# A change to a kernel

A Trainium2 kernel in raw Bass. Each change is traced through the code before it is run; then its result is given, and at the end why.

## The inputs

From the reference program:

~~~python
D_MODEL = 1024
BATCH = 1
SEQ = 128
DEPTH = 4
DEC_BATCH = 1
DEC_SEQ = 128
PAST_LEN = 128
GRID_W = 64
N_MIXERS = 3
N_DN = (DEPTH + 2) // 3
N_SC = (DEPTH + 1) // 3
N_NA = DEPTH // 3
N_DENSE = (DEPTH + 1) // 2
N_MOE = DEPTH // 2
DN_DK = 128
DN_DV = 128
DN_HEADS = D_MODEL // DN_DK
DN_CONV = 3
DN_CHUNK = 64
SC_CONV = 3
NA_HD = 64
NA_HEADS = D_MODEL // NA_HD
WIN_H = 8
WIN_W = 16
NA_QB = WIN_W
NA_KB = 2 * WIN_W
D_FF = 2816
N_EXPERTS = 8
TOP_K = 2
D_FF_EXPERT = 1408
EPS = 1e-6
NEG_INF = -1e30
kernel_name = "hybrid_diffusion_trunk_step"
~~~

The reference program's inputs, by name, type and shape:

~~~text
x_prompt: float32 [1, 128, 1024]
x_sample: float32 [1, 128, 1024]
state_dn: float32 [1, 2, 2, 8, 128, 128]
cache_na_k: float32 [1, 1, 16, 128, 64]
cache_na_v: float32 [1, 1, 16, 128, 64]
c: float32 [1, 1024]
c_ctx: float32 [1024]
ada_w: float32 [4, 1024, 6144]
ada_b: float32 [4, 6144]
norm_mix: float32 [4, 1024]
norm_ffn: float32 [4, 1024]
dn_w_in: float32 [2, 1024, 4096]
dn_w_ab: float32 [2, 1024, 32]
dn_conv: float32 [2, 3, 3072]
dn_a_log: float32 [2, 2, 8]
dn_dt_bias: float32 [2, 2, 8]
dn_norm: float32 [2, 128]
dn_w_out: float32 [2, 1024, 1024]
sc_w_in: float32 [1, 1024, 3072]
sc_conv: float32 [1, 3, 1024]
sc_w_out: float32 [1, 1024, 1024]
na_w_qkv: float32 [1, 1024, 3072]
na_q_norm: float32 [1, 64]
na_k_norm: float32 [1, 64]
na_rpb: float32 [1, 16, 15, 31]
na_w_out: float32 [1, 1024, 1024]
ff_w_gu: float32 [2, 1024, 5632]
ff_w_down: float32 [2, 2816, 1024]
moe_router: float32 [2, 1024, 8]
moe_w_gu: float32 [2, 8, 1024, 2816]
moe_w_down: float32 [2, 8, 1408, 1024]
~~~

## The kernel

This version passes the check below. Parts that the changes do not touch are left out, as marked.

~~~python
from contextlib import ExitStack
import numpy as np
import concourse.bass as bass
from concourse import mybir
ALU = mybir.AluOpType
ACT = mybir.ActivationFunctionType
AX = mybir.AxisListType
F32 = mybir.dt.float32
P = 128
DM = 1024
KC = DM // P
T = 128
NT = 2 * T
DEPTH = 4
H = 8
NH = 16
HD = 64
DFF, DFE, NE, TOP_K = 2816, 1408, 8, 2
N_PAR = 12 + 8 + 3 + 4 + 2
GRID_W, WIN_H, WIN_W = 64, 8, 16
EPS = 1e-6
NEG = -1e30
SLOTS = 11
SLOT = 3072
SCR = 3
LEV = 6
KIND = ["dn", "sc", "na", "dn"]
C_ID, C_ONE, C_TF, C_TB, C_BLK, C_NAM, C_LEV = 0, 128, 256, 384, 512, 640, 768
C_RK = C_LEV + LEV * 2 * P
NCONST = C_RK + NE * NE
# ... lines 31 to 49 left out
class Plan:
    def __init__(self):
        self.first, self.slot, self.before, self.arrived = [], [], [], []
        self.scratch, self.scratch_before = {}, {}
        holder, landed, ptr, held, k = [None] * SLOTS, [0] * SLOTS, 0, [], 0
        def add(n, dmas):
            nonlocal ptr
            for _ in range(n):
                while ptr in held:
                    ptr = (ptr + 1) % SLOTS
                landed[ptr] += 16 * dmas
                self.slot.append(ptr)
                self.before.append(holder[ptr])
                self.arrived.append(landed[ptr])
                holder[ptr] = ("unit", len(self.slot) - 1)
                ptr = (ptr + 1) % SLOTS
# ... lines 66 to 78 left out
                k += 1
            held = []
            f["ffn"] = len(self.slot)
            add(SLOTS * (2 if l % 2 == 0 else NE), 3)
            self.first.append(f)
PLAN = Plan()
DN_LAYERS = [l for l in range(DEPTH) if KIND[l] == "dn"]
def trunk(nc, a, outs):
    y_p, y_s, new_dn, new_k, new_v = outs
    with ExitStack() as ctx:
        def sb(name, shape):
            return ctx.enter_context(nc.sbuf_tensor(name, shape, F32))
        def sem(name):
            return ctx.enter_context(nc.semaphore(name))
        ring = sb("ring", [P, SLOTS, SLOT])
        xT = sb("xT", [P, KC, NT])
        hT = sb("hT", [P, KC, NT])
        cst = sb("cst", [P, NCONST])
        par = sb("par", [P, 9, P])
        mod = sb("mod", [P, 6 * KC, 2])
        gsc = sb("gsc", [P, 2, KC, 2])
        csil = sb("csil", [P, 2, KC])
        eps = sb("eps", [P, 1])
        rstd = sb("rstd", [P, NT])
        work = sb("work", [P, 10240])
        wab = sb("wab", [P, KC, 32])
        rout = sb("rout", [P, KC, NE])
        arow = sb("arow", [P, 32])
        sm = sb("sm", [P, 24, 32])
        ps = ctx.enter_context(nc.psum_tensor("ps", [P, 8, 512], F32))
        rpad = nc.dram_tensor("rpb_rows", (NH * 3, GRID_W * 127), F32, kind="Internal").ap()
        ident = cst[:, C_ID:C_ID + P]
        ones = cst[:, C_ONE:C_ONE + P]
        tri = [cst[:, C_TF:C_TF + P], cst[:, C_TB:C_TB + P]]
        blk64 = cst[:, C_BLK:C_BLK + P]
        def level(l, transposed=False):
            v = cst[:, C_LEV + 2 * l * P:C_LEV + (2 * l + 2) * P].rearrange("p (d n) -> p d n", d=2)
            if transposed:
                return [v[:, 1, :], v[:, 0, :]]
            return [v[:, 0, :], v[:, 1, :]]
        def wk(off, *dims):
            n = int(np.prod(dims))
            assert off + n <= 10240
            v = work[:, off:off + n]
            if len(dims) == 1:
                return v
            names = "abcd"[:len(dims)]
            return v.rearrange("p (%s) -> p %s" % (" ".join(names), " ".join(names)),
                               **dict(zip(names, dims)))
        def scratch(l, off, *dims):
            s0 = PLAN.scratch[l]
            v = ring[:, s0:s0 + SCR, :].rearrange("p s n -> p (s n)")[:, off:off + int(np.prod(dims))]
            assert off + int(np.prod(dims)) <= SCR * SLOT
            if len(dims) == 1:
                return v
            names = "abcd"[:len(dims)]
            return v.rearrange("p (%s) -> p %s" % (" ".join(names), " ".join(names)),
                               **dict(zip(names, dims)))
        mixT = wk(0, KC, NT)
        W1, W2, W3, W4 = 2048, 4096, 6144, 8192
        xtok = wk(0, 2, DM)
        prow = wk(2048, 9, P)
        gate_s = wk(W1, 3, NT)
        act_s = wk(W1 + 768, 3, NT)
        rk = wk(W1 + 1536, 2, 2, NE * NE).rearrange("p a b (e f) -> p a b e f", e=NE)
        comb_b = wk(W2, NE, NT)
        sc_b, sc_c = wk(W1, 2, 2, NT), wk(W1 + 1024, 2, 2, NT)
        sc_cu = wk(W2, 2, 2, 2, 130)
        sc_y = wk(W3, 2, 2, NT)
        qT, kT, zT = wk(W1, KC, NT), wk(W2, KC, NT), wk(W3, KC, NT)
        vtok = wk(W4, H, 2, P)
        ktok = hT[:, 0:4, :].rearrange("p a b -> p (a b)").rearrange("p (h n) -> p h n", h=H)
        na_bias = wk(W3, NH, P)
        na_vtok = wk(W4, 2, DM)
        rpb_sb = wk(W4, 127)
        slot_in = [sem(f"slot_in{i}") for i in range(SLOTS)]
        consts_in, x_in, par_in = sem("consts_in"), sem("x_in"), sem("par_in")
        small_in = sem("small_in")
        s0_in, ctx_in, rpb_in, rpb_rows, bias_in = (sem("s0_in"), sem("ctx_in"), sem("rpb_in"),
                                                    sem("rpb_rows"), sem("bias_in"))
        state_out = [sem("state_out0"), sem("state_out1")]
        kv_out, y_out = sem("kv_out"), sem("y_out")
        unit_done = sem("unit_done")
        p_pro, p_ss, p_gu, p_ab = (sem("p_" + n) for n in ("pro", "ss", "gu", "ab"))
        p_l2, p_vt, p_kt, p_ct, p_rt, p_cb, p_fin = (sem("p_" + n) for n in ("l2", "vt", "kt", "ct", "rt", "cb", "fin"))
        p_kk, p_m, p_mu, p_t, p_ks, p_y, p_z, p_tz, p_o = (
            sem("p_" + n) for n in ("kk", "m", "mu", "t", "ks", "y", "z", "tz", "o"))
        p_s, p_pt, p_av = sem("p_s"), sem("p_pt"), sem("p_av")
        d_chain, d_pro, d_mod, d_x, d_h, d_prod, d_act, d_mix, d_conv, d_l2, d_vt, d_kt, d_ct = (
            sem("d_" + n) for n in ("chain", "pro", "mod", "x", "h", "prod", "act", "mix", "conv", "l2",
                                    "vt", "kt", "ct"))
        d_gate, d_lg, d_comb, d_fin = sem("d_gate"), sem("d_lg"), sem("d_comb"), sem("d_fin")
        d_dec, d_qd, d_m, d_u, d_r0, d_y, d_z, d_v = (
            sem("d_" + n) for n in ("dec", "qd", "m", "u", "r0", "y", "z", "v"))
        d_loc, d_max, d_p, d_pt = (sem("d_" + n) for n in ("loc", "max", "p", "pt"))
        a_chain, a_pro, a_sq, a_rs, a_h, a_pj, a_sl, a_silu, a_l2sq, a_l2r, a_gate = (
            sem("a_" + n) for n in ("chain", "pro", "sq", "rs", "h", "pj", "sl", "silu", "l2sq", "l2r", "gate"))
        a_dec, a_qe, a_t, a_o, a_lg, a_cb = (sem("a_" + n) for n in ("dec", "qe", "t", "o", "lg", "cb"))
        a_cp, a_exp, a_pt, a_mix = (sem("a_" + n) for n in ("cp", "exp", "pt", "mix"))
        o_z = sem("o_z")
        ctx.enter_context(nc.allow_non_contiguous_dma("weight panels and small parameters"))
        IN_UNITS = {"dn": 16, "sc": 12, "na": 12}
        PJ0 = {0: 0, 1: 16, 2: 24, 3: 36}
        SL0 = {0: 0, 3: 12}
        L20 = {0: 0, 2: 12, 3: 20}
        VT0, KT0 = {0: 0, 2: 4, 3: 8}, {0: 0, 2: 2, 3: 4}
        MIX0 = {0: 0, 1: 4, 3: 8}
        SMALL = {0: 48, 1: 64, 3: 112}
        FFN0 = [0, 22, 110, 132]
        FB = [0, 1, 7]
        ROWS = [64, 64, 64, 64, 73, 24, 2, 73, 16]
        def last_in(j):
            return 3 if j >= 3 else {0: 2, 1: 2, 2: 5}[j]
        def nth(hd, k):
            return 2 * (LEV - 1) * (hd // 2) + 2 * k + hd % 2 + 1
        def ps4(b):
            return ps[:, b, :].rearrange("p (c n) -> p c n", c=4)
        def sv(i, *dims):
            n = int(np.prod(dims))
            v = sm[:, i, 0:n]
            if len(dims) == 1:
                return v
            names = "abcd"[:len(dims)]
            return v.rearrange("p (%s) -> p %s" % (" ".join(names), " ".join(names)),
                               **dict(zip(names, dims)))
        DTB, EXPA, U_, BCP, MAX0, AU, EX, LN1, EB, G_, B1, BETA, GC, TG, EG, KD, NEG_EG, BKD = range(18)
        LG, CMB, MX4, GQ = 18, 19, 20, 21
        def AT(l, p): return scratch(l, 2560 * p, 4, P)
        def QD(l, p): return scratch(l, 2560 * p + 512, 4, P)
        def TT(l, p): return scratch(l, 2560 * p + 1024, 4, P)
        def UU(l, p): return scratch(l, 2560 * p + 1536, 4, P)
        def MM(l, p): return scratch(l, 2560 * p + 2048, 4, P)
        def S0(l): return scratch(l, 5120, 2, H, P)
        def STG(l, p): return scratch(l, 7168 + 256 * p, 2, P)
        def QE(l, p): return scratch(l, 7680 + 256 * p, 2, P)
        def R0(l, p): return scratch(l, 8192 + 256 * p, 2, P)
        def VS(l, p): return scratch(l, 8704 + 256 * p, 2, P)
        def CB(l, b): return scratch(l, 520 * b, 2, 2, 130)
        def CY(l, b): return scratch(l, 1040 + 512 * b, 2, NT)
        def SQ(l, b): return scratch(l, (7168 if KIND[l] == "na" else 2560) + 512 * b, 512)
        def RS(l, b): return scratch(l, (8192 if KIND[l] == "na" else 3584) + 512 * b, 512)
        def SS(p): return scratch(2, 4096 + 768 * p, 2, 384)
        def PT(p): return scratch(2, 5632 + 768 * p, 2, 384)
        kctok, vctx, kctxT = scratch(2, 0, NH * HD), scratch(2, 1024, NH, HD), scratch(2, 2048, KC, P)
        ktok_na = scratch(2, 3072, NH * HD)
        def pair(t, w):
            return t[:, 2 * w:2 * w + 2, :].rearrange("p c n -> p (c n)")
        block = ctx.enter_context(nc.Block())
        @block.sync
        def _(sp):
# ... lines 229 to 231 left out
            def slot_free(n):
# ... lines 233 to 235 left out
                if kind == "unit":
                    sp.wait_ge(unit_done, m + 1)
                elif m == 1:
                    sp.wait_ge(a_mix, KC)
# ... lines 240 to 244 left out
            def panel(n, w, n0, width):
                slot_free(n)
                dst = ring[:, PLAN.slot[n], 0:KC * width].rearrange("p (k n) -> p k n", k=KC)
                sp.dma_start(dst, w[:, n0:n0 + width].rearrange("(k p) n -> p k n", p=P)) \
                    .then_inc(slot_in[PLAN.slot[n]], 16)
            def ffn_unit(s, gate, up, down):
                g = ring[:, s, 0:KC * P].rearrange("p (k n) -> p k n", k=KC)
                v = ring[:, s, KC * P:2 * KC * P].rearrange("p (k n) -> p k n", k=KC)
                sp.dma_start(g, gate).then_inc(slot_in[s], 16)
                sp.dma_start(v, up).then_inc(slot_in[s], 16)
                sp.dma_start(ring[:, s, 2 * KC * P:SLOT], down).then_inc(slot_in[s], 16)
            for l in range(DEPTH):
                f = PLAN.first[l]
# ... lines 258 to 268 left out
                def dense(it, j):
                    gu, dn = a["ff_w_gu"][l // 2], a["ff_w_down"][l // 2]
                    c = it * DFE + j * P
                    ffn_unit(PLAN.slot[n0 + j],
                             gu[:, bass.ds(c, P)].rearrange("(k p) n -> p k n", p=P),
                             gu[:, bass.ds(c + DFF, P)].rearrange("(k p) n -> p k n", p=P),
                             dn[bass.ds(c, P), :])
                def expert(it, j):
                    gu, dn = a["moe_w_gu"][l // 2], a["moe_w_down"][l // 2]
                    e = bass.ds(it, 1)
                    ffn_unit(PLAN.slot[n0 + j],
                             gu[e, :, j * P:(j + 1) * P].rearrange("e (k p) n -> p (e k) n", p=P),
                             gu[e, :, DFE + j * P:DFE + (j + 1) * P].rearrange("e (k p) n -> p (e k) n", p=P),
                             dn[e, j * P:(j + 1) * P, :].rearrange("e p n -> (e p) n"))
# ... lines 283 to 286 left out
                with sp.Fori(1, 2 if l % 2 == 0 else NE) as it:
                    for j in range(SLOTS):
                        sp.wait_ge(unit_done, it * SLOTS + (n0 + j - SLOTS + 1))
                        unit(it, j)
            sp.wait_ge(d_fin, 4)
# ... lines 292 to 295 left out
        def _(po):
            def rows(k, r0, src):
                po.dma_start(prow[r0:r0 + src.shape[0], k, 0:src.shape[1]], src).then_inc(par_in, 16)
# ... lines 299 to 308 left out
            for half in range(2):
                for r, nm in enumerate(("na_q_norm", "na_k_norm")):
                    po.dma_start(prow[r:r + 1, 6, half * HD:(half + 1) * HD], a[nm]).then_inc(par_in, 16)
            rows(8, 0, a["c_ctx"].rearrange("(n p) -> n p", p=P))
            rows(8, 8, a["c"][0].rearrange("(n p) -> n p", p=P))
            def dn_small(j):
                po.dma_start(wab[:], a["dn_w_ab"][j].rearrange("(k p) n -> p k n", p=P)).then_inc(small_in, 16)
                po.dma_start(arow[0:1, 0:16], a["dn_a_log"][j:j + 1].rearrange("o d h -> o (d h)")) \
                    .then_inc(small_in, 16)
                po.dma_start(arow[0:1, 16:32], a["dn_dt_bias"][j:j + 1].rearrange("o d h -> o (d h)")) \
                    .then_inc(small_in, 16)
            def dn_states(l):
                i, j = DN_LAYERS.index(l), l // 3
                if PLAN.scratch_before[l] is not None:
                    po.wait_ge(unit_done, PLAN.scratch_before[l] + 1)
                for d in range(2):
                    po.dma_start(S0(l)[:, d], a["state_dn"][0, j, d].rearrange("h k v -> k h v")) \
                        .then_inc(s0_in, 16)
                for h in range(H):
                    po.wait_ge(a_o, H * i + h + 1)
                    po.dma_start(new_dn[0, j, :, h].rearrange("d k v -> k d v"), STG(l, h % 2)) \
                        .then_inc(state_out[h % 2], 16)
# ... lines 331 to 343 left out
            for r in range(2):
                for r2 in range(2):
                    src = bass.AP(rpad.tensor, (r2 - r + 1) * GRID_W * 127 + 63,
                                  [[126, GRID_W], [3 * GRID_W * 127, NH], [1, GRID_W]])
                    po.dma_start(na_bias[r * GRID_W:(r + 1) * GRID_W, :, r2 * GRID_W:(r2 + 1) * GRID_W],
                                 src).then_inc(bias_in, 16)
            po.wait_ge(unit_done, PLAN.scratch_before[2] + 1)
            po.dma_start(kctok.rearrange("p (h d) -> p h d", h=NH),
                         a["cache_na_k"][0, 0].rearrange("h l d -> l h d")).then_inc(ctx_in, 16)
# ... lines 353 to 366 left out
        def _(pe):
            def mm(out, lhsT, rhs, start=True, stop=True, **kw):
                return pe.matmul(out, lhsT, rhs, start=start, stop=stop, **kw)
            def arrive(n):
                pe.wait_ge(slot_in[PLAN.slot[n]], PLAN.arrived[n])
            pe.wait_ge(consts_in, 16)
            pe.wait_ge(x_in, 32)
            for b in range(4):
                for k in range(2):
                    for g in range(2):
                        c = 2 * b + k
                        ins = pe.transpose(ps[:, 2 + b, (2 * k + g) * P:(2 * k + g + 1) * P],
                                           xtok[:, g, c * P:(c + 1) * P], ident)
                ins.then_inc(p_pro, 1)
            pe.wait_ge(par_in, 16 * N_PAR)
            for k, r in enumerate(ROWS):
                ins = pe.transpose(ps[:, [0, 1, 6][k // 4], (k % 4) * P:(k % 4) * P + r],
                                   prow[0:r, k, :], ident[0:r, 0:r])
            ins.then_inc(p_pro, 1)
            pe.wait_ge(a_pro, 1)
            def ada(l):
                f = PLAN.first[l]["ada"]
                if l > 0:
                    pe.wait_ge(d_mod, l)
                for i in range(16):
                    arrive(f + i)
                    w = ring[:, PLAN.slot[f + i], :].rearrange("p (k n) -> p k n", k=KC)
                    for c in range(3):
                        n = 3 * i + c
                        for k in range(KC):
                            ins = mm(ps[:, 6, 2 * n:2 * n + 2], w[:, k, c * P:(c + 1) * P], csil[:, :, k],
                                     k == 0, k == KC - 1)
                    ins.then_inc(unit_done, 1)
            def norm(s):
                for k in range(KC):
                    if k % 4 == 0:
                        pe.wait_ge(a_sq, 2 * s + k // 4 + 1)
                    ins = mm(ps[:, 7, 0:NT], ones, hT[:, k, :], k == 0, k == KC - 1)
                ins.then_inc(p_ss, 1)
            def project(n, b, rhs, s=None):
                arrive(n)
                w = ring[:, PLAN.slot[n], 0:KC * 256].rearrange("p (k n) -> p k n", k=KC)
                for c in range(2):
                    for k in range(KC):
                        if s is not None and c == 0:
                            pe.wait_ge(d_h, 8 * s + k + 1)
                            pe.wait_ge(a_h, 8 * s + k + 1)
                        ins = mm(ps[:, b, c * NT:(c + 1) * NT], w[:, k, c * P:(c + 1) * P], rhs[:, k, :],
                                 k == 0, k == KC - 1)
                ins.then_inc(unit_done, 1)
            def out_proj(l):
                for i in range(4):
                    if i >= 2:
                        pe.wait_ge(d_x, 8 * l + i - 1)
                    project(PLAN.first[l]["out"] + i, i % 2, mixT)
            def sums(l, w, src_bank, mat):
                pe.wait_ge(a_l2sq, L20[l] + w + 1)
                if w >= 2:
                    pe.wait_ge(a_l2r, L20[l] + w - 1)
                mm(ps[:, src_bank, :], mat, SQ(l, w % 2)).then_inc(p_l2, 1)
            def deltanet(l):
                i = DN_LAYERS.index(l)
# ... lines 429 to 434 left out
                for g in range(2):
                    for k in range(KC):
                        mm(ps[:, 6, 32 * g:32 * g + 32], hT[:, k, g * P:(g + 1) * P], wab[:, k, :],
                           k == 0, k == KC - 1)
                mm(ps[:, 6, 64:96], ones[0:1, :], arow[0:1, :]).then_inc(p_ab, 1)
                pe.wait_ge(a_sl, SL0[l] + 12)
                for m in range(4):
# ... lines 442 to 457 left out
                for d in range(2):
                    mm(ps[:, 7, 16 * d:16 * d + 16], tri[d], sv(G_, 32)[:, 16 * d:16 * d + 16])
                mm(ps[:, 7, 32:64], ones, sv(G_, 32)).then_inc(p_ab, 1)
                pe.wait_ge(s0_in, 32 * (i + 1))
                pe.wait_ge(d_kt, KT0[l] + 2)
                def combos():
                    for d in range(2):
                        for g in range(2):
                            yield 2 * d + g, d, g
                def cols(b, c):
                    return ps[:, b, c * P:(c + 1) * P]
# ... lines 469 to 483 left out
                def s_t(lev):
                    def f(h, p, hd, X, Y, Z):
                        if lev == 0:
                            pe.wait_ge(d_qd, hd + 1)
                            pe.wait_ge(a_qe, hd + 1)
                        else:
                            pe.wait_ge(d_u, nth(hd, lev - 1))
                        for c, d, g in combos():
                            ins = pe.transpose(cols(X, c), UU(l, p)[:, c, :], ident)
                        ins.then_inc(p_t, 1)
                    return f
                def s_m(lev):
                    def f(h, p, hd, X, Y, Z):
                        pe.wait_ge(a_t, nth(hd, lev - 1))
                        for c, d, g in combos():
                            ins = mm(cols(X, c), AT(l, p)[:, c, :], TT(l, p)[:, c, :])
                        ins.then_inc(p_m, 1)
                    return f
                def s_mu(lev):
                    def f(h, p, hd, X, Y, Z):
                        pe.wait_ge(d_m, nth(hd, lev - 1))
                        for c, d, g in combos():
                            ins = mm(cols(Y, c), MM(l, p)[:, c, :], UU(l, p)[:, c, :])
                        ins.then_inc(p_mu, 1)
                    return f
                def s_y(h, p, hd, X, Y, Z):
                    pe.wait_ge(d_u, nth(hd, LEV - 2))
                    pe.wait_ge(d_r0, hd + 1)
                    for c, d, g in combos():
                        ins = mm(cols(X, c), UU(l, p)[:, c, :], vtok[:, h, 0, :] if g == 0 else R0(l, p)[:, d, :])
                    ins.then_inc(p_y, 1)
                def s_z(h, p, hd, X, Y, Z):
                    pe.wait_ge(d_y, hd + 1)
                    for c, d, g in combos():
                        src, dst = (slice(0, 64), slice(64, 128)) if d == 0 else (slice(64, 128), slice(0, 64))
                        ins = mm(ps[dst, Y, c * P:(c + 1) * P], AT(l, p)[src, c, dst], MM(l, p)[src, c, :])
                    ins.then_inc(p_z, 1)
                def s_tz(h, p, hd, X, Y, Z):
                    pe.wait_ge(d_z, hd + 1)
                    for c, d, g in combos():
                        dst = slice(64, 128) if d == 0 else slice(0, 64)
                        ins = mm(ps[dst, X, c * P:(c + 1) * P], UU(l, p)[dst, c, dst], TT(l, p)[dst, c, :])
                    ins.then_inc(p_tz, 1)
                def s_o(h, p, hd, X, Y, Z):
                    pe.wait_ge(d_v, hd + 1)
                    for g in range(2):
                        terms = [(MM(l, p)[:, 2 * d + g, :], QD(l, p)[:, 2 * d + g, :]) for d in range(2)]
                        if g == 1:
                            terms += [(S0(l)[:, d, h, :], QE(l, p)[:, d, :]) for d in range(2)]
                        for t, (x, y) in enumerate(terms):
                            mm(cols(Y, g), x, y, t == 0, t == len(terms) - 1)
                    for d in range(2):
                        ins = mm(cols(Y, 2 + d), ktok[:, h, :], VS(l, p)[:, d, :])
                    ins.then_inc(p_o, 1)
# ... lines 538 to 548 left out
            def shortconv(l):
                u = PLAN.first[l]["in"]
                for n in range(12):
                    j, part = n // 3, n % 3
                    if n >= 2:
                        m = n - 2
                        if m % 3 == 2:
                            pe.wait_ge(d_prod, m // 3 + 1)
                        else:
                            pe.wait_ge(a_pj, PJ0[l] + 2 * (m // 3) + m % 3 + 1)
                    project(u + n, n % 2, hT, 2 * l if n == 0 else None)
                pe.wait_ge(d_mix, MIX0[l] + 4)
# ... lines 561 to 591 left out
                def scores(j):
                    p = j % 2
                    if j >= 2:
                        pe.wait_ge(d_loc, j - 1)
                        pe.wait_ge(a_cp, j - 1)
                    for hh in range(2):
                        r, b = slice(64 * hh, 64 * hh + 64), 2 * p + hh
                        mm(ps[:, b, 0:128], qT[r, j, P:NT], kT[r, j, P:NT])
                        mm(ps[:, b, 128:256], qT[r, j, P:NT], kctxT[r, j, :])
                        ins = mm(ps[:, b, 256:384], qT[r, j, 0:P], kT[r, j, 0:P])
                    ins.then_inc(p_s, 1)
# ... lines 603 to 647 left out
            def ffn(l):
                n0, c0 = PLAN.first[l]["ffn"], FFN0[l]
                revs = 2 if l % 2 == 0 else NE
                if l % 2 == 1:
                    router(l)
                def gate_up(it, j, first):
                    n = n0 + j
                    pe.wait_ge(slot_in[PLAN.slot[n]], it * 48 + PLAN.arrived[n])
                    if not first or j >= 3:
                        pe.wait_ge(d_act, it * SLOTS + (c0 + j - last_in(j) + 1))
                    w = ring[:, PLAN.slot[n], 0:2 * KC * P].rearrange("p (v k n) -> p v k n", v=2, k=KC)
                    for v in range(2):
                        for k in range(KC):
# ... lines 661 to 663 left out
                            ins = mm(ps[:, FB[j % 3], v * NT:(v + 1) * NT], w[:, v, k, :], hT[:, k, :],
                                     k == 0, k == KC - 1)
                    ins.then_inc(p_gu, 1)
                def down(it, j, start=False, stop=False):
                    pe.wait_ge(d_act, it * SLOTS + (c0 + j + 1))
                    if start and l % 2 == 1:
                        pe.wait_ge(a_cb, 4 * (l // 2 + 1))
                    w = ring[:, PLAN.slot[n0 + j], 2 * KC * P:SLOT]
                    for k in range(KC):
                        ins = mm(ps[:, 2 + k // 2, (k % 2) * NT:(k % 2 + 1) * NT], w[:, k * P:(k + 1) * P],
                                 act_s[:, j % 3, :], start and k % 2 == 0, stop, skip_group_check=True)
                    return ins.then_inc(unit_done, 1)
                gate_up(0, 0, True)
                for j in range(1, SLOTS):
# ... lines 678 to 691 left out
                norm(2 * l + 1)
                ffn(l)
            pe.wait_ge(d_x, 8 * DEPTH)
            for m in range(4):
                for c in range(4):
                    g, ch = m // 2, 4 * (m % 2) + c
                    ins = pe.transpose(ps[:, [0, 1, 6, 7][m], c * P:(c + 1) * P], xT[:, ch, g * P:(g + 1) * P], ident)
                ins.then_inc(p_fin, 1)
        @block.scalar
        def _(act):
            chained = [0]
            def link(ins):
                chained[0] += 1
                ins.then_inc(a_chain, 1)
                act.wait_ge(a_chain, chained[0])
            def f(out, in_, fn, **kw):
                return act.activation(out, in_, fn, **kw)
            def inv_sqrt(out, src, scale):
                link(f(out, src, ACT.Ln, scale=scale, bias=eps[:, 0:1]))
                return f(out, out, ACT.Exp, scale=-0.5)
            act.wait_ge(d_pro, 6)
            f(csil[:].rearrange("p g k -> p (g k)"), par[:, 8, 0:16], ACT.Silu).then_inc(a_pro, 1)
            def norm(s):
                for half in range(2):
                    if s > 0:
                        act.wait_ge(d_x, 4 * s - 2 + 2 * half)
                    else:
                        act.wait_ge(d_pro, 6)
                    f(hT[:, 4 * half:4 * half + 4, :], xT[:, 4 * half:4 * half + 4, :], ACT.Square).then_inc(a_sq, 1)
                act.wait_ge(p_ss, s + 1)
                link(f(rstd[:], ps[:, 7, 0:NT], ACT.Ln, scale=1.0 / DM, bias=eps[:, 0:1]))
                f(rstd[:], rstd[:], ACT.Exp, scale=-0.5).then_inc(a_rs, 1)
                l, m = s // 2, s % 2
                for k in range(KC):
                    act.wait_ge(d_h, 8 * s + k + 1)
                    f(hT[:, k, P:NT], mixT[:, k, P:NT], ACT.Identity, scale=gsc[:, m, k, 1:2],
                      bias=mod[:, 24 * m + k, 1:2]).then_inc(a_h, 1)
            def group(l, w, src, scale):
                f(SQ(l, w % 2), src, ACT.Square).then_inc(a_l2sq, 1)
            def group_rs(l, w, bank, scale):
                act.wait_ge(p_l2, L20[l] + w + 1)
                if w >= 2:
                    act.wait_ge(d_l2, L20[l] + w - 1)
                inv_sqrt(RS(l, w % 2), ps[:, bank, :], scale).then_inc(a_l2r, 1)
            def groups(l, srcs, w0, scale, ready):
                n = len(srcs)
                for w in range(n + 1):
                    if w < n:
                        ready(w)
                        if w >= 2:
                            act.wait_ge(p_l2, L20[l] + w0 + w - 1)
                        group(l, w0 + w, srcs[w], scale)
                    if w >= 1:
                        group_rs(l, w0 + w - 1, 2 + (w0 + w - 1) % 2, scale)
            def deltanet(l):
# ... lines 747 to 750 left out
                for w in range(17):
                    if w < 16:
                        act.wait_ge(unit_done, u + w + 1)
                        if w < 12:
                            if w >= 2:
# ... lines 756 to 758 left out
                        else:
                            f(pair(zT, w - 12), ps[:, w % 2, :], ACT.Silu).then_inc(a_pj, 1)
                    if 1 <= w <= 12:
                        act.wait_ge(d_conv, 13 * i + w + 1)
# ... lines 763 to 770 left out
                link(f(sv(EX, 32), sv(AU, 32), ACT.Exp, scale=-1.0))
                f(sv(LN1, 32), sv(EX, 32), ACT.Ln, bias=ones[:, 0:1]).then_inc(a_gate, 1)
                act.wait_ge(d_gate, 3 * i + 3)
                f(sv(EG, 32), sv(GC, 32), ACT.Exp)
                f(sv(KD, 32), sv(TG, 32), ACT.Exp).then_inc(a_gate, 1)
                def flat(t):
                    return t.rearrange("p c n -> p (c n)")
                def s_qe(h, p, hd, X, Y):
                    act.wait_ge(p_kk, hd + 1)
                    f(QE(l, p), ps4(X)[:, 1:4:2, :], ACT.Exp).then_inc(a_qe, 1)
                def s_dec(h, p, hd, X, Y):
                    act.wait_ge(d_dec, hd + 1)
                    f(flat(TT(l, p)), flat(TT(l, p)), ACT.Exp).then_inc(a_dec, 1)
                def s_t(lev):
                    def g(h, p, hd, X, Y):
                        act.wait_ge(p_t, nth(hd, lev))
                        f(flat(TT(l, p)), ps[:, X, :], ACT.Copy).then_inc(a_t, 1)
                    return g
                def s_o(h, p, hd, X, Y):
                    act.wait_ge(p_o, hd + 1)
                    if hd >= 2:
                        act.wait_ge(state_out[p], 16 * (hd // 2))
                    f(mixT[:, h, :], ps[:, Y, 0:NT], ACT.Copy)
                    f(flat(STG(l, p)), ps[:, Y, NT:2 * NT], ACT.Copy).then_inc(a_o, 1)
# ... lines 795 to 801 left out
            def shortconv(l):
                u = PLAN.first[l]["in"]
                for j in range(4):
                    if j >= 2:
                        act.wait_ge(d_mix, MIX0[l] + j - 1)
                    for part, t in ((0, sc_b), (1, sc_c)):
                        act.wait_ge(unit_done, u + 3 * j + part + 1)
                        f(t[:, j % 2].rearrange("p c n -> p (c n)"), ps[:, (3 * j + part) % 2, :],
                          ACT.Copy).then_inc(a_pj, 1)
            def attention(l):
                u = PLAN.first[l]["in"]
                dest = [pair(t, w) for t in (qT, kT, mixT) for w in range(4)]
                for w in range(12):
                    act.wait_ge(unit_done, u + w + 1)
                    f(dest[w], ps[:, w % 2, :], ACT.Copy).then_inc(a_pj, 1)
                groups(l, [pair(qT, w) for w in range(4)] + [pair(kT, w) for w in range(4)], 0, 1.0 / HD,
                       lambda w: act.wait_ge(a_pj, PJ0[l] + 12) if w == 0 else None)
                def soft(j):
                    p = j % 2
                    act.wait_ge(p_s, j + 1)
                    if j >= 2:
                        act.wait_ge(p_pt, j - 1)
                    for hh in range(2):
                        ins = f(SS(p)[:, hh, P:3 * P], ps[:, 2 * p + hh, P:3 * P], ACT.Copy)
                    ins.then_inc(a_cp, 1)
                def expo(j):
                    p = j % 2
                    act.wait_ge(d_max, j + 1)
                    for hh in range(2):
                        for m, (x, y) in enumerate(((0, 2 * P), (2 * P, 3 * P))):
                            ins = f(SS(p)[:, hh, x:y], SS(p)[:, hh, x:y], ACT.Exp,
                                    bias=sv(MX4, 32)[:, 8 * p + 2 * m + hh:8 * p + 2 * m + hh + 1],
                                    accum_out=sv(MX4, 32)[:, 8 * p + 4 + 2 * m + hh:8 * p + 5 + 2 * m + hh])
                    ins.then_inc(a_exp, 1)
                def after(j):
                    p = j % 2
                    act.wait_ge(p_pt, j + 1)
                    f(PT(p)[:, 0, :], ps[:, 4, 0:384], ACT.Copy).then_inc(a_pt, 1)
                    act.wait_ge(p_av, j + 1)
                    f(mixT[:, j, :], ps[:, 6 + p, 0:NT], ACT.Copy).then_inc(a_mix, 1)
# ... lines 842 to 847 left out
            def ffn(l):
                c0, revs = FFN0[l], 2 if l % 2 == 0 else NE
                if l % 2 == 1:
# ... lines 851 to 853 left out
                    for b in range(4):
                        act.wait_ge(p_cb, 4 * i + b + 1)
                        f(comb_b[:, 2 * b:2 * b + 2, :].rearrange("p e n -> p (e n)"), ps[:, 2 + b, :],
                          ACT.Copy).then_inc(a_cb, 1)
                def unit(it, j, first):
                    act.wait_ge(p_gu, it * SLOTS + (c0 + j + 1))
                    if not first or j >= 3:
                        act.wait_ge(d_act, it * SLOTS + (c0 + j - last_in(j) + 1))
                    f(gate_s[:, j % 3, :], ps[:, FB[j % 3], 0:NT], ACT.Silu).then_inc(a_silu, 1)
                for j in range(SLOTS):
                    unit(0, j, True)
                with act.Fori(1, revs) as it:
                    for j in range(SLOTS):
                        unit(it, j, False)
            for l in range(DEPTH):
                norm(2 * l)
                {"dn": deltanet, "sc": shortconv, "na": attention}[KIND[l]](l)
                norm(2 * l + 1)
                ffn(l)
        @block.vector
        def _(dve):
            chained = [0]
            def link(ins):
                chained[0] += 1
                ins.then_inc(d_chain, 1)
                dve.wait_ge(d_chain, chained[0])
            tt, ts, stt, cp = dve.tensor_tensor, dve.tensor_scalar, dve.scalar_tensor_tensor, dve.tensor_copy
            dve.memset(eps[:], EPS)
            for b in range(4):
                dve.wait_ge(p_pro, b + 1)
                cp(pair(xT, b), ps[:, 2 + b, :]).then_inc(d_pro, 1)
            dve.wait_ge(p_pro, 5)
            dve.wait_ge(consts_in, 16)
            for k, r in enumerate(ROWS):
                ins = cp(par[:, k, 0:r], ps[:, [0, 1, 6][k // 4], (k % 4) * P:(k % 4) * P + r])
            ins.then_inc(d_pro, 1)
            ts(sv(GQ, 2)[:, 0:1], ones[:, 0:1], float(HD) ** -0.5, None, ALU.mult).then_inc(d_pro, 1)
            def modulation(l):
                dve.wait_ge(unit_done, PLAN.first[l]["ada"] + 16)
                dve.wait_ge(d_x, 8 * l)
                if l == 0:
                    dve.wait_ge(d_pro, 6)
                link(tt(mod[:], ps[:, 6, 0:96].rearrange("p (n g) -> p n g", g=2),
                        par[:, l, 0:48, None].to_broadcast([P, 48, 2]), ALU.add))
                for m in range(2):
                    ins = stt(gsc[:, m], mod[:, 24 * m + 8:24 * m + 16, :], 1.0,
                              par[:, l, 48 + 8 * m:56 + 8 * m, None].to_broadcast([P, KC, 2]), ALU.add, ALU.mult)
                ins.then_inc(d_mod, 1)
                dve.wait_ge(d_mod, l + 1)
            def norm(s):
                m = s % 2
                dve.wait_ge(a_rs, s + 1)
                for k in range(KC):
                    link(tt(mixT[:, k, :], xT[:, k, :], rstd[:], ALU.mult))
                    ts(hT[:, k, 0:P], mixT[:, k, 0:P], gsc[:, m, k, 0:1], mod[:, 24 * m + k, 0:1],
                       ALU.mult, ALU.add).then_inc(d_h, 1)
            def residual(b, bank, col):
                for c in range(2):
                    for g in range(2):
                        k = 2 * b + c
                        ins = stt(xT[:, k, g * P:(g + 1) * P], ps[:, bank, c * NT + g * P:c * NT + (g + 1) * P],
                                  mod[:, col + k, g:g + 1], xT[:, k, g * P:(g + 1) * P], ALU.mult, ALU.add)
                ins.then_inc(d_x, 1)
            def out_proj(l):
                for i in range(4):
                    dve.wait_ge(unit_done, PLAN.first[l]["out"] + i + 1)
                    residual(i, i % 2, 16)
            def conv(y, x, w):
                def v(t):
                    return t.rearrange("p (g n) -> p g n", g=2)
                link(ts(v(y), x[:, :, 1:129], w(1), None, ALU.mult))
                link(stt(v(y), x[:, :, 0:128], w(0), v(y), ALU.mult, ALU.add))
                return stt(v(y), x[:, :, 2:130], w(2), v(y), ALU.mult, ALU.add)
            def conv2(ys, xs, ws):
                def v(t):
                    return t.rearrange("p (g n) -> p g n", g=2)
# ... lines 930 to 939 left out
            def bc(x, d, n):
                return x
            def deltanet(l):
                i = DN_LAYERS.index(l)
                if PLAN.scratch_before[l] is not None:
                    dve.wait_ge(unit_done, PLAN.scratch_before[l] + 1)
                for b in range(2):
                    dve.memset(CB(l, b)[:, :, :, 0:1], 0.0)
                    ins = dve.memset(CB(l, b)[:, :, :, 129:130], 0.0)
                ins.then_inc(d_conv, 1)
                for w in range(12):
# ... lines 951 to 954 left out
                    conv2([CY(l, b)[:, c, :] for c in range(2)], [CB(l, b)[:, c] for c in range(2)],
                          [lambda tap, n=2 * w + c: par[:, 4 + l, 24 * tap + n:24 * tap + n + 1]
                           for c in range(2)]).then_inc(d_conv, 1)
                dve.wait_ge(p_ab, 2 * i + 1)
                ab = ps[:, 6, 0:64].rearrange("p (g d k h) -> p d g k h", g=2, d=2, k=2)
                link(cp(sv(DTB, 32), ps[:, 6, 64:96]))
                dtb = sv(DTB, 32)[:, 16:32].rearrange("p (d h) -> p d h", d=2)
                link(tt(sv(U_, 2, 2, H), ab[:, :, :, 0, :], dtb[:, :, None, :].to_broadcast([P, 2, 2, H]), ALU.add))
                cp(sv(BCP, 2, 2, H), ab[:, :, :, 1, :])
                ts(sv(MAX0, 32), sv(U_, 32), 0.0, None, ALU.max).then_inc(d_gate, 1)
                dve.wait_ge(rpb_rows, 16)
                for m in range(4):
                    dve.wait_ge(p_vt, VT0[l] + m + 1)
                    cp(vtok[:, 2 * m:2 * m + 2].rearrange("p h g n -> p (h g n)"), ps[:, 4 + m % 2, :]).then_inc(d_vt, 1)
                for w in range(8):
                    t = pair(qT if w < 4 else kT, w % 4)
                    dve.wait_ge(a_l2r, L20[l] + w + 1)
                    stt(t, t, float(P) ** -0.5 if w < 4 else 1.0, RS(l, w % 2), ALU.mult, ALU.mult).then_inc(d_l2, 1)
                dve.wait_ge(a_gate, 2 * i + 1)
                link(tt(sv(B1, 32), sv(MAX0, 32), sv(LN1, 32), ALU.add))
# ... lines 975 to 979 left out
                for m in range(2):
                    dve.wait_ge(p_kt, KT0[l] + m + 1)
                    cp(ktok[:, 4 * m:4 * m + 4].rearrange("p h n -> p (h n)"), ps[:, 4 + m, :]).then_inc(d_kt, 1)
                dve.wait_ge(p_ab, 2 * i + 2)
                link(cp(sv(GC, 32), ps[:, 7, 0:32]))
                tt(sv(TG, 32), ps[:, 7, 32:64], sv(GC, 32), ALU.subtract).then_inc(d_gate, 1)
                dve.wait_ge(a_gate, 2 * i + 2)
                ts(sv(NEG_EG, 32), sv(EG, 32), -1.0, None, ALU.mult)
                link(tt(sv(BKD, 32), sv(BETA, 32), sv(KD, 32), ALU.mult))
                def col(k, d, g, h):
                    n = (2 * d + g) * H + h
                    return sv(k, 32)[:, n:n + 1]
                def halves(t, m, out, op):
                    for d in range(2):
                        ins = tt(out[:, 2 * d:2 * d + 2, :], t[:, 2 * d:2 * d + 2, :],
                                 m[d][:, None, :].to_broadcast([P, 2, P]), op)
                    return ins
# ... lines 997 to 1010 left out
                def s_qd(h, p, hd, X, Y, Z):
                    dve.wait_ge(a_dec, hd + 1)
                    link(halves(TT(l, p), tri, TT(l, p), ALU.mult))
                    for d in range(2):
                        tt(QD(l, p)[:, 2 * d:2 * d + 2, :], ps4(Y)[:, 2:4, :], TT(l, p)[:, 2 * d:2 * d + 2, :], ALU.mult)
                        for g in range(2):
                            c = 2 * d + g
                            ins = stt(AT(l, p)[:, c, :], ps4(Y)[:, g, :], col(BETA, d, g, h), TT(l, p)[:, c, :],
                                      ALU.mult, ALU.mult)
                    link(ins)
                    link(halves(AT(l, p), level(0, True), MM(l, p), ALU.mult))
                    tt(UU(l, p), ident[:, None, :].to_broadcast([P, 4, P]), MM(l, p), ALU.subtract).then_inc(d_qd, 1)
                def s_m(lev):
                    def f(h, p, hd, X, Y, Z):
                        dve.wait_ge(p_m, nth(hd, lev - 1))
                        halves(ps4(X), level(lev), MM(l, p), ALU.mult).then_inc(d_m, 1)
                    return f
                def s_u(lev):
                    def f(h, p, hd, X, Y, Z):
                        dve.wait_ge(p_mu, nth(hd, lev - 1))
                        tt(UU(l, p), UU(l, p), ps4(Y), ALU.subtract).then_inc(d_u, 1)
                    return f
                def s_y(h, p, hd, X, Y, Z):
                    dve.wait_ge(p_y, hd + 1)
                    cp(MM(l, p), ps4(X)).then_inc(d_y, 1)
                def s_z(h, p, hd, X, Y, Z):
                    dve.wait_ge(p_z, hd + 1)
                    cp(TT(l, p)[64:128, 0:2, :], ps4(Y)[64:128, 0:2, :])
                    cp(TT(l, p)[0:64, 2:4, :], ps4(Y)[0:64, 2:4, :]).then_inc(d_z, 1)
                def s_v(h, p, hd, X, Y, Z):
                    dve.wait_ge(p_tz, hd + 1)
# ... lines 1042 to 1060 left out
                for m in range(4):
# ... lines 1062 to 1065 left out
                    dve.wait_ge(d_l2, L20[l] + 8 + m + 1)
                    tt(t, t, pair(zT, m), ALU.mult).then_inc(d_mix, 1)
            def shortconv(l):
                u = PLAN.first[l]["in"]
# ... lines 1070 to 1073 left out
                for j in range(4):
                    b = j % 2
                    dve.wait_ge(a_pj, PJ0[l] + 2 * j + 2)
                    dve.wait_ge(unit_done, u + 3 * j + 3)
                    tt(sc_cu[:, b].rearrange("p c g n -> p (c g) n")[:, :, 1:129],
                       sc_c[:, b].rearrange("p c (g n) -> p (c g) n", g=2), ps4((3 * j + 2) % 2),
                       ALU.mult).then_inc(d_prod, 1)
                    dve.wait_ge(d_prod, j + 1)
                    link(conv2([sc_y[:, b, c, :] for c in range(2)], [sc_cu[:, b, c] for c in range(2)],
                               [lambda tap, n=2 * j + c: par[:, 5, 8 * tap + n:8 * tap + n + 1]
                                for c in range(2)]))
                    tt(mixT[:, 2 * j:2 * j + 2, :], sc_y[:, b], sc_b[:, b], ALU.mult).then_inc(d_mix, 1)
            def attention(l):
                dve.wait_ge(bias_in, 64)
                link(tt(na_bias, na_bias, cst[:, None, C_NAM:C_NAM + P].to_broadcast([P, NH, P]), ALU.add))
                for m in range(2):
                    dve.wait_ge(p_ct, m + 1)
                    cp(kctxT[:, 4 * m:4 * m + 4, :].rearrange("p c n -> p (c n)"), ps[:, 6 + m, :]).then_inc(d_ct, 1)
                for m in range(4):
                    dve.wait_ge(p_vt, VT0[l] + m + 1)
# ... lines 1094 to 1103 left out
                def local(j):
                    p = j % 2
                    dve.wait_ge(p_s, j + 1)
                    dve.wait_ge(a_cp, j + 1)
                    for hh in range(2):
                        ins = tt(SS(p)[:, hh, 0:P], ps[:, 2 * p + hh, 0:P], na_bias[:, 2 * j + hh, :], ALU.add)
                    ins.then_inc(d_loc, 1)
                    dve.wait_ge(d_loc, j + 1)
                    mx = sv(MX4, 32)[:, 8 * p:8 * p + 4]
                    dve.tensor_reduce(mx[:, 0:2], SS(p)[:, :, 0:2 * P], AX.X, ALU.max)
                    link(dve.tensor_reduce(mx[:, 2:4], SS(p)[:, :, 2 * P:3 * P], AX.X, ALU.max))
                    ts(mx, mx, -1.0, None, ALU.mult).then_inc(d_max, 1)
                def weigh(j):
                    p = j % 2
                    dve.wait_ge(a_exp, j + 1)
                    su = sv(MX4, 32)[:, 8 * p + 4:8 * p + 8]
                    link(dve.reciprocal(su, su))
                    for hh in range(2):
                        for m, (x, y) in enumerate(((0, 2 * P), (2 * P, 3 * P))):
                            ins = ts(SS(p)[:, hh, x:y], SS(p)[:, hh, x:y], su[:, 2 * m + hh:2 * m + hh + 1], None,
                                     ALU.mult)
                    ins.then_inc(d_p, 1)
# ... lines 1126 to 1163 left out
                def unit(it, j, first):
                    dve.wait_ge(a_silu, it * SLOTS + (c0 + j + 1))
                    if not first or j >= 3:
                        dve.wait_ge(unit_done, it * SLOTS + (PLAN.first[l]["ffn"] + j - last_in(j) + 1))
                    ins = tt(act_s[:, j % 3, :], gate_s[:, j % 3, :], ps[:, FB[j % 3], NT:2 * NT], ALU.mult)
                    if moe:
                        ins.then_inc(d_prod, 1)
                        dve.wait_ge(d_prod, it * SLOTS + (m0 + j + 1))
                        cb = comb_b[:, bass.ds(it, 1), :].rearrange("p e n -> p (e n)")
                        ins = tt(act_s[:, j % 3, :], act_s[:, j % 3, :], cb, ALU.mult)
                    ins.then_inc(d_act, 1)
# ... lines 1175 to 1192 left out
_INS = ["x_prompt", "x_sample", "state_dn", "cache_na_k", "cache_na_v", "c", "c_ctx", "ada_w", "ada_b",
# ... lines 1194 to 1196 left out
_OUTS = [(1, T, DM), (1, T, DM), (1, 2, 2, H, P, P), (1, 1, NH, T, HD), (1, 1, NH, T, HD)]
def kernel(**inputs):
# ... lines 1199 to 1202 left out
    for name in _INS + ["consts"]:
        x = shape_constants() if name == "consts" else np.ascontiguousarray(inputs[name])
        arrays[f"in_{name}"] = x
        args[name] = nc.dram_tensor(f"in_{name}", x.shape, mybir.dt.from_np(x.dtype), kind="ExternalInput").ap()
    outs = [nc.dram_tensor(f"out_{i}", shape, F32, kind="ExternalOutput").ap() for i, shape in enumerate(_OUTS)]
# ... lines 1208 to 1211 left out
~~~

## The check

Each version is built for the chip and then run in the instruction-level simulator with its race detector on. The run must end, and the outputs must be finite and agree with the reference within bounds. A version can fail by a data race, a semaphore race, a deadlock, NaN or inf, wrong values, a read of memory that it has not written, or a refusal by the build. The simulator fills memory that was never written with NaN and refuses most reads of bytes that still belong to an earlier tile.

## Change 1, to the kernel above

~~~diff
--- before.py
+++ after.py
@@ -97,7 +97,7 @@
         par = sb("par", [P, 9, P])
         mod = sb("mod", [P, 6 * KC, 2])
         gsc = sb("gsc", [P, 2, KC, 2])
-        csil = sb("csil", [P, 2, KC])
+        csil = sb("csil", [P, KC, 32])
         eps = sb("eps", [P, 1])
         rstd = sb("rstd", [P, NT])
         work = sb("work", [P, 10240])
@@ -142,6 +142,7 @@
         act_s = wk(W1 + 768, 3, NT)
         rk = wk(W1 + 1536, 2, 2, NE * NE).rearrange("p a b (e f) -> p a b e f", e=NE)
         comb_b = wk(W2, NE, NT)
+        ada_rows = wk(W2, 2, 384)
         sc_b, sc_c = wk(W1, 2, 2, NT), wk(W1 + 1024, 2, 2, NT)
         sc_cu = wk(W2, 2, 2, 2, 130)
         sc_y = wk(W3, 2, 2, NT)
@@ -159,7 +160,8 @@
         state_out = [sem("state_out0"), sem("state_out1")]
         kv_out, y_out = sem("kv_out"), sem("y_out")
         unit_done = sem("unit_done")
-        p_pro, p_ss, p_gu, p_ab = (sem("p_" + n) for n in ("pro", "ss", "gu", "ab"))
+        p_pro, p_ss, p_gu, p_ab, p_at = (sem("p_" + n) for n in ("pro", "ss", "gu", "ab", "at"))
+        d_ae, d_ar = sem("d_ae"), sem("d_ar")
         p_l2, p_vt, p_kt, p_ct, p_rt, p_cb, p_fin = (sem("p_" + n) for n in ("l2", "vt", "kt", "ct", "rt", "cb", "fin"))
         p_kk, p_m, p_mu, p_t, p_ks, p_y, p_z, p_tz, p_o = (
             sem("p_" + n) for n in ("kk", "m", "mu", "t", "ks", "y", "z", "tz", "o"))
@@ -386,17 +388,28 @@
             pe.wait_ge(a_pro, 1)
             def ada(l):
                 f = PLAN.first[l]["ada"]
-                if l > 0:
-                    pe.wait_ge(d_mod, l)
-                for i in range(16):
-                    arrive(f + i)
-                    w = ring[:, PLAN.slot[f + i], :].rearrange("p (k n) -> p k n", k=KC)
-                    for c in range(3):
-                        n = 3 * i + c
-                        for k in range(KC):
-                            ins = mm(ps[:, 6, 2 * n:2 * n + 2], w[:, k, c * P:(c + 1) * P], csil[:, :, k],
-                                     k == 0, k == KC - 1)
-                    ins.then_inc(unit_done, 1)
+                pe.wait_ge(d_mod, l)
+                for i in range(17):
+                    if i < 16:
+                        arrive(f + i)
+                        if i >= 2:
+                            pe.wait_ge(d_ae, 16 * l + i - 1)
+                        w = ring[:, PLAN.slot[f + i], :].rearrange("p (k n) -> p k n", k=KC)
+                        for m in range(2):
+                            for j in range(4):
+                                k = 2 * j + m
+                                ins = mm(ps[32 * j:32 * j + 32, i % 2, 0:384], csil[:, k, :], w[:, k, :],
+                                         m == 0, m == 1)
+                        ins.then_inc(unit_done, 1)
+                    if i >= 1:
+                        t = i - 1
+                        pe.wait_ge(d_ae, 16 * l + t + 1)
+                        if t >= 2:
+                            pe.wait_ge(d_ar, 16 * l + t - 1)
+                        for c in range(3):
+                            ins = pe.transpose(ps[:, 6 + t % 2, c * P:(c + 1) * P],
+                                               ada_rows[:, t % 2, c * P:(c + 1) * P], ident)
+                        ins.then_inc(p_at, 1)
             def norm(s):
                 for k in range(KC):
                     if k % 4 == 0:
@@ -710,7 +723,7 @@
                 link(f(out, src, ACT.Ln, scale=scale, bias=eps[:, 0:1]))
                 return f(out, out, ACT.Exp, scale=-0.5)
             act.wait_ge(d_pro, 6)
-            f(csil[:].rearrange("p g k -> p (g k)"), par[:, 8, 0:16], ACT.Silu).then_inc(a_pro, 1)
+            f(csil[:, :, 0:2], par[:, 8, 0:16].rearrange("p (g k) -> p k g", g=2), ACT.Silu).then_inc(a_pro, 1)
             def norm(s):
                 for half in range(2):
                     if s > 0:
@@ -879,6 +892,7 @@
                 dve.wait_ge(d_chain, chained[0])
             tt, ts, stt, cp = dve.tensor_tensor, dve.tensor_scalar, dve.scalar_tensor_tensor, dve.tensor_copy
             dve.memset(eps[:], EPS)
+            dve.memset(csil[:], 0.0)
             for b in range(4):
                 dve.wait_ge(p_pro, b + 1)
                 cp(pair(xT, b), ps[:, 2 + b, :]).then_inc(d_pro, 1)
@@ -889,11 +903,23 @@
             ins.then_inc(d_pro, 1)
             ts(sv(GQ, 2)[:, 0:1], ones[:, 0:1], float(HD) ** -0.5, None, ALU.mult).then_inc(d_pro, 1)
             def modulation(l):
-                dve.wait_ge(unit_done, PLAN.first[l]["ada"] + 16)
                 dve.wait_ge(d_x, 8 * l)
+                for i in range(17):
+                    if i < 16:
+                        dve.wait_ge(unit_done, PLAN.first[l]["ada"] + i + 1)
+                        if i >= 2:
+                            dve.wait_ge(p_at, 16 * l + i - 1)
+                        cp(ada_rows[:, i % 2, :], ps[:, i % 2, 0:384]).then_inc(d_ae, 1)
+                    if i >= 1:
+                        t = i - 1
+                        dve.wait_ge(p_at, 16 * l + t + 1)
+                        part = ps[:, 6 + t % 2, 0:384].rearrange("p (c j m) -> p c m j", c=3, j=4)
+                        dve.tensor_reduce(mod[:, 3 * t:3 * t + 3, :], part[:, :, 0:2, :], AX.X, ALU.add) \
+                            .then_inc(d_ar, 1)
+                dve.wait_ge(d_ar, 16 * (l + 1))
                 if l == 0:
                     dve.wait_ge(d_pro, 6)
-                link(tt(mod[:], ps[:, 6, 0:96].rearrange("p (n g) -> p n g", g=2),
+                link(tt(mod[:], mod[:],
                         par[:, l, 0:48, None].to_broadcast([P, 48, 2]), ALU.add))
                 for m in range(2):
                     ins = stt(gsc[:, m], mod[:, 24 * m + 8:24 * m + 16, :], 1.0,
~~~

### Trace

1. The hunks, in order.
 - `csil` goes from `[P, 2, KC]` to `[P, KC, 32]` in SBUF (64 B to 1024 B per partition).
 - `ada_rows = wk(W2, 2, 384)` is a new view on `work` columns 4096 to 4863.
 - Semaphores `p_at`, `d_ae` and `d_ar` are added.
 - PE `ada`: 17 steps, matmuls into banks 0 and 1 at partitions 32j, transposes into banks 6 and 7. The `if l > 0` goes from the `d_mod` wait.
 - ACT: Silu writes `csil[:, :, 0:2]`.
 - DVE: a memset of `csil`.
 - DVE `modulation`: copies banks 0/1 to `ada_rows`, reduces banks 6/7 into `mod`, then adds the bias in place. The single wait for `ada` + 16 becomes a wait per unit.

2. `csil`. DVE issues `dve.memset(csil[:], 0.0)` before all of its `d_pro` increments. ACT runs `act.wait_ge(d_pro, 6)` and then writes columns 0:2. The sixth `d_pro` is a later DVE instruction, and the Trainium skill describes VectorE's queue as strict FIFO with a pipeline drain between its ops. PE reads after `pe.wait_ge(a_pro, 1)`, so it follows both. The Silu shapes are `[P, 8, 2]` on each side: `par[:, 8, g*8+k]` goes to `csil[:, k, g]`. Columns 2:32 stay zero, so no NaN can enter through them.

3. Matmul geometry. `mm(ps[32 * j:32 * j + 32, i % 2, 0:384], csil[:, k, :], w[:, k, :], m == 0, m == 1)` has stationary 128x32, moving 128x384 (3072/8 = 384) and output 32x384 fp32 = 1536 B, inside one bank. Start partitions are 0, 32, 64 and 96, the column-tile positions. With m outer, four groups are open at once in one bank. Does one start clear another's bits? The Trainium skill's PSUM page makes the zero region bank × quadrant and calls groups in different quadrants independent. Each j has its own quadrant, so k=2j overwrites and k=2j+1 accumulates. All 128 partitions are written.

4. Arithmetic. Row 32j+g of the copy holds the partial sum over k=2j, 2j+1 for group g. The transpose of chunk c gives `[n, 32j+g]`. The rearrange `"p (c j m) -> p c m j"` with c=3, j=4 leaves m=32; the slice 0:2 gives `[P, 3, 2, 4]`, and the X reduction gives `[P, 3, 2]`, matching `mod[:, 3t:3t+3, :]`. For t=0 this is chunks 0..2, for t=7 chunks 21..23, for t=15 chunks 45..47: the old n = 3i + c. It reads one PSUM tensor and writes fp32 SBUF, which VectorE may do. The values agree with the removed form.

5. Banks 0/1 inside `ada`. At i=2 PE waits for `d_ae` ≥ 16l+1, the copy of unit 0 out of bank 0. At i=8 it waits for 16l+7, the copy of unit 6. At i=15 it waits for 16l+14, the copy of unit 13 out of bank 1. The reuse is ordered. At i=0 and 1 of l=0, `a_pro` follows the DVE read of the parameter transposes. For l>0 the printed `down` waits for `d_act`, which follows both the ACT and the DVE read of the gate banks; the last calls of the FFN are left out, but each unit must pass `down`. Nothing open remains here.

6. `ada_rows`. The copy at i waits for `p_at` ≥ 16l+i-1, the transposes of t=i-2, which used the same half. PE reads t after `d_ae` ≥ 16l+t+1. Earlier occupants: `prow` ends at 2048+1152 = 3200, clear of 4096. `comb_b` is read by DVE in the previous FFN where that is MoE, and `dve.wait_ge(d_x, 8 * l)` at the start of `modulation` covers those reads. Later writers of W2 come after PE has passed `ada`, or on DVE after all `p_at` waits. No overlap.

7. Progress. DVE step i needs unit i, and PE unit i needs only the copy of i-2. PE transposes t need the reduction of t-2, which DVE makes in step t-1 from transposes that PE has already issued. At the end, i=16, PE does only t=15 after `d_ae` 16l+16, and DVE then reduces t=15. No cycle forms. `d_ar` ends at 16(l+1), as its closing wait expects. `wait_ge(d_mod, 0)` at l=0 is trivially met.

8. Banks 6/7 inside `ada`. Transposes t=2 wait for `d_ar` 16l+1 (bank 6 reduced), and t=15 waits for 16l+14, the reduction of t=13 in bank 7. Within `ada`, reuse is guarded. What guards the next user of bank 7 after t=15, where 6 + 15 % 2 = 7? The last instruction of `ada` is the transpose with `then_inc(p_at, 1)`; DVE then waits for `p_at` 16l+16 and runs `tensor_reduce` on `ps[:, 7, 0:384]`. PE does not wait for `d_ar` 16(l+1) anywhere in `ada`.

9. Another user of bank 7 is PE `norm(s)`: `mm(ps[:, 7, 0:NT], ones, hT[:, k, :], ...)`, guarded only by `pe.wait_ge(a_sq, 2 * s + k // 4 + 1)`. For l=0, ACT makes `a_sq` 1 and 2 after `d_pro` ≥ 6, which DVE reaches before `modulation(0)`. For s=2l, ACT waits for `d_x` 8l-2 and 8l, which `modulation(l)` also waits for before it begins. Thus `a_sq` carries nothing about the reduction of t=15, and is normally long met.

10. Could the call order save it? The calls of `ada` and `norm(2l)` on PE are in the left-out lines 678 to 691. If `ada(l)` comes first, the norm matmuls follow the final transpose at once while DVE reads columns 0:256 of the same bank. If `norm(2l)` came first, ACT's Ln read of `ps[:, 7, 0:NT]` after `p_ss` would be unordered with transpose t=1 into bank 7: PE waits there only for `d_ae`, and DVE's copies do not wait for `a_rs`. The old `ada` used bank 6 alone, so neither order needed a wait on bank 7. No printed line supplies one, and the diff adds none outside `ada`.

11. Overwriting also matters for values: the norm sums could replace columns 0:256 before t=15 is reduced into the last chunks of `mod`. The Trainium skill's PSUM page says that a TensorE write and a VectorE read in one bank × quadrant at once collide. Bank 6 after t=14 is safer: its next users come behind `d_h`, thus behind `modulation`.

12. Forecast: addressing, arithmetic and the internal ping-pong hold, but the reduction of t=15 out of bank 7 and the RMS-norm matmuls into bank 7 are unordered, already at layer 0. The race detector should report this as a data race before wrong values are compared. The remaining doubt is an unseen wait in the left-out loop.

Verdict before the run: it fails with a data race (chance of passing: 7 in 100).

### Result

The version was refused by the build.

~~~text
AssertionError: ran out of SBUF while allocating tensor sm (dt.float32[128, 24, 32]); need 3072B, have 2240B (base=227104, top=229344)
  line 1234, in kernel: trunk(nc, args, outs)
  line 107, in trunk: sm = sb("sm", [P, 24, 32])
  line 90, in sb: return ctx.enter_context(nc.sbuf_tensor(name, shape, F32))
~~~

## Trying a fix

The allocator places `sm` last: it needs 3072 B per partition and 2240 B remain, 832 B short. The diff's `csil = sb("csil", [P, KC, 32])` takes 1024 B where 64 B sufficed, 960 B more. A repair needs 32 finite stationary columns per k without new space. Only output rows 32j and 32j+1 are used, so windows starting at 2k may overlap: 14 + 32 = 46 columns. `ROWS` ends in 16, so `par[:, 8, 64:110]` is free and holds them. The hazard of steps 8 to 10 also needs mending: odd transposes move to bank 5, free since the first copy follows `d_x` 8l, and `ada` ends by waiting for the last reduction. That serves either call order.

~~~diff
--- before.py
+++ after.py
@@ -98,5 +98,5 @@
         mod = sb("mod", [P, 6 * KC, 2])
         gsc = sb("gsc", [P, 2, KC, 2])
-        csil = sb("csil", [P, KC, 32])
+        csil = par[:, 8, 64:110]
         eps = sb("eps", [P, 1])
         rstd = sb("rstd", [P, NT])
@@ -399,5 +399,5 @@
                             for j in range(4):
                                 k = 2 * j + m
-                                ins = mm(ps[32 * j:32 * j + 32, i % 2, 0:384], csil[:, k, :], w[:, k, :],
+                                ins = mm(ps[32 * j:32 * j + 32, i % 2, 0:384], csil[:, 2 * k:2 * k + 32], w[:, k, :],
                                          m == 0, m == 1)
                         ins.then_inc(unit_done, 1)
@@ -408,7 +408,8 @@
                             pe.wait_ge(d_ar, 16 * l + t - 1)
                         for c in range(3):
-                            ins = pe.transpose(ps[:, 6 + t % 2, c * P:(c + 1) * P],
+                            ins = pe.transpose(ps[:, 6 - t % 2, c * P:(c + 1) * P],
                                                ada_rows[:, t % 2, c * P:(c + 1) * P], ident)
                         ins.then_inc(p_at, 1)
+                pe.wait_ge(d_ar, 16 * (l + 1))
             def norm(s):
                 for k in range(KC):
@@ -724,5 +725,6 @@
                 return f(out, out, ACT.Exp, scale=-0.5)
             act.wait_ge(d_pro, 6)
-            f(csil[:, :, 0:2], par[:, 8, 0:16].rearrange("p (g k) -> p k g", g=2), ACT.Silu).then_inc(a_pro, 1)
+            f(csil[:, 0:16].rearrange("p (k g) -> p k g", g=2),
+              par[:, 8, 0:16].rearrange("p (g k) -> p k g", g=2), ACT.Silu).then_inc(a_pro, 1)
             def norm(s):
                 for half in range(2):
@@ -893,5 +895,5 @@
             tt, ts, stt, cp = dve.tensor_tensor, dve.tensor_scalar, dve.scalar_tensor_tensor, dve.tensor_copy
             dve.memset(eps[:], EPS)
-            dve.memset(csil[:], 0.0)
+            dve.memset(csil, 0.0)
             for b in range(4):
                 dve.wait_ge(p_pro, b + 1)
@@ -914,5 +916,5 @@
                         t = i - 1
                         dve.wait_ge(p_at, 16 * l + t + 1)
-                        part = ps[:, 6 + t % 2, 0:384].rearrange("p (c j m) -> p c m j", c=3, j=4)
+                        part = ps[:, 6 - t % 2, 0:384].rearrange("p (c j m) -> p c m j", c=3, j=4)
                         dve.tensor_reduce(mod[:, 3 * t:3 * t + 3, :], part[:, :, 0:2, :], AX.X, ALU.add) \
                             .then_inc(d_ar, 1)
~~~

With no `csil` allocation the total is 64 B below that of the passing version, so `sm` fits. The overlapping windows put other finite Silu values only into rows that the reduction skips. Bank 7 is no longer touched by `ada`, and the closing `d_ar` wait orders banks 5 and 6 before later users; DVE needs nothing from PE past the last `p_at`, so no cycle arises. The remaining risks are the four interleaved accumulation groups in one bank and the left-out lines. Chance of passing: 77 in 100.

The patched version passed the check.

The run confirms that `sm` fits and that outputs and order pass; the patched version was not run on a chip. It cures the shortage and keeps the 32-column form. "A repair needs 32 finite stationary columns per k" is too strong: zeroing the PSUM rows once should also serve. That the `par` columns and bank 5 are free rests partly on left-out lines. The closing wait holds PE back, perhaps more than needed.

## Why change 1 failed

The deciding rule is capacity: the Trainium skill's SBUF page gives 224 KiB per partition less 16 KiB of descriptor scratch, about 208 KiB. The `sb` tensors of the failing version add up to 213636 B before any padding. Before the change they came to 212676 B; by the allocator's own figures `sm` then had 3200 B to go into, 128 B more than it takes.

On a chip. The build refuses this version, so no program exists and nothing reaches a chip.

The trace in hindsight. Step 2 failed. Step 1 had recorded "64 B to 1024 B per partition", but step 2 checked only order, shapes and zero columns; that the larger tensor fits was assumed. No step added up SBUF.

All sizes are printed. `ring` is 135168 B, `work` 40960, `xT` and `hT` 8192 each, `cst` 2368 × 4 = 9472, `par` 4608, `sm` 3072, `rstd`, `wab` and the new `csil` 1024 each, `mod` 384, `rout` 256, `gsc` and `arow` 128 each, `eps` 4. That is about 800 B over the roughly 212,800 B, where the old `csil` stayed only about 150 B under.

Steps 8 to 12 named a second fault, bank 7 between the reduction of t=15 and `norm`. The printed lines support it, but a wait in the left-out lines 678 to 691 is not excluded, and it was not run, because the build stopped first. The patched version does not have it: `ada` alternates banks 6 and 5, and ends with `pe.wait_ge(d_ar, 16 * (l + 1))`. Step 12 was wrong to rank this race first, since a refused build comes before any simulation.

To carry over. When a change enlarges an SBUF tensor, even by under 1 KiB, add up every allocation in bytes, with some allowance for padding, against the 208 KiB that remain after the descriptor scratch. Here 960 B of growth met 128 B of room.
